# HGRN2 heads: in-order ACT and DVE beside PE, with a staged weight prefetch queue and reordered score work

A Trainium2 kernel in Tile, reviewed for correctness before it was run.

## The reference

~~~python
import math
import jax, jax.numpy as jnp
from jax import lax
import numpy as np
D_MODEL = 1024
BATCH = 1
SEQ = 512
DEPTH = 2
N_MIXERS = 2
N_SSD_LAYERS = (DEPTH + 1) // 2
N_HGRN_LAYERS = DEPTH // 2
SSD_EXPAND = 2
SSD_D_INNER = SSD_EXPAND * D_MODEL
SSD_HEAD_DIM = 64
SSD_N_HEADS = SSD_D_INNER // SSD_HEAD_DIM
SSD_N_GROUPS = 4
SSD_HEADS_PER_GROUP = SSD_N_HEADS // SSD_N_GROUPS
SSD_D_STATE = 128
SSD_CONV_WIDTH = 4
SSD_CHUNK = 128
SSD_BC_DIM = SSD_N_GROUPS * SSD_D_STATE
SSD_CONV_DIM = SSD_D_INNER + 2 * SSD_BC_DIM
SSD_IN_DIM = SSD_D_INNER + SSD_CONV_DIM + SSD_N_HEADS
HGRN_EXPAND = 128
HGRN_N_HEADS = D_MODEL // HGRN_EXPAND
HGRN_HEAD_V = D_MODEL // HGRN_N_HEADS
HGRN_CHUNK = 64
HGRN_IN_DIM = 4 * D_MODEL
D_FF = 4 * D_MODEL
PLE_DIM = 256
DEEPNORM_ALPHA = (2.0 * DEPTH) ** 0.25
DEEPNORM_BETA = (8.0 * DEPTH) ** -0.25
LN_EPS = 1e-5
RMS_EPS = 1e-5
kernel_name = "hybrid_ssd_hgrn2_deepnorm_trunk"
def layer_norm(x, g, b):
    xf = x.astype(jnp.float32)
    mu = jnp.mean(xf, axis=-1, keepdims=True)
    xc = xf - mu
    var = jnp.mean(xc * xc, axis=-1, keepdims=True)
    y = xc * lax.rsqrt(var + LN_EPS) * g.astype(jnp.float32) + b.astype(jnp.float32)
    return y.astype(x.dtype)
def rms_norm(x, w):
    xf = x.astype(jnp.float32)
    return xf * lax.rsqrt(jnp.mean(xf * xf, axis=-1, keepdims=True) + RMS_EPS) * w.astype(jnp.float32)
def causal_depthwise_conv(u, w, b):
    k, c = w.shape
    out = lax.conv_general_dilated(u, w[:, None, :].astype(u.dtype), window_strides=(1,),
                                   padding=[(k - 1, 0)], dimension_numbers=('NWC', 'WIO', 'NWC'),
                                   feature_group_count=c)
    return out + b
def segsum_exp(a):
    t = a.shape[-1]
    cs = jnp.cumsum(a, axis=-1)
    seg = cs[..., :, None] - cs[..., None, :]
    mask = jnp.tril(jnp.ones((t, t), dtype=bool))
    return jnp.exp(jnp.where(mask, seg, -jnp.inf))
def ssd_mixer(u, w_in, conv_w, conv_b, dt_bias, a_log, d_skip, norm_w, w_out):
    bsz, seq, _ = u.shape
    nc = seq // SSD_CHUNK
    g_, r_, p_, n_ = SSD_N_GROUPS, SSD_HEADS_PER_GROUP, SSD_HEAD_DIM, SSD_D_STATE
    zxbcdt = u @ w_in
    z, xbc, dt = jnp.split(zxbcdt, [SSD_D_INNER, SSD_D_INNER + SSD_CONV_DIM], axis=-1)
    xbc = jax.nn.silu(causal_depthwise_conv(xbc, conv_w, conv_b))
    xs, bm, cm = jnp.split(xbc, [SSD_D_INNER, SSD_D_INNER + SSD_BC_DIM], axis=-1)
    xs = xs.astype(jnp.float32).reshape(bsz, nc, SSD_CHUNK, g_, r_, p_)
    bm = bm.astype(jnp.float32).reshape(bsz, nc, SSD_CHUNK, g_, n_)
    cm = cm.astype(jnp.float32).reshape(bsz, nc, SSD_CHUNK, g_, n_)
    dt = jax.nn.softplus(dt.astype(jnp.float32) + dt_bias.astype(jnp.float32))
    a = -jnp.exp(a_log.astype(jnp.float32))
    dt = dt.reshape(bsz, nc, SSD_CHUNK, g_, r_)
    da = dt * a.reshape(g_, r_)
    xdt = xs * dt[..., None]
    a_cs = jnp.cumsum(da, axis=2)
    decay = segsum_exp(jnp.moveaxis(da, 2, -1))
    cb = jnp.einsum('bclgn,bcsgn->bcgls', cm, bm)
    y_diag = jnp.einsum('bcgls,bcgrls,bcsgrp->bclgrp', cb, decay, xdt)
    decay_to_end = jnp.exp(a_cs[:, :, -1:] - a_cs)
    states = jnp.einsum('bclgn,bclgr,bclgrp->bcgrpn', bm, decay_to_end, xdt)
    chunk_decay = jnp.exp(a_cs[:, :, -1])
    def step(h, inp):
        st, dec = inp
        return h * dec[..., None, None] + st, h
    h0 = jnp.zeros((bsz, g_, r_, p_, n_), jnp.float32)
    _, prev = lax.scan(step, h0, (jnp.moveaxis(states, 1, 0), jnp.moveaxis(chunk_decay, 1, 0)))
    prev = jnp.moveaxis(prev, 0, 1)
    y_off = jnp.einsum('bclgn,bcgrpn,bclgr->bclgrp', cm, prev, jnp.exp(a_cs))
    y = y_diag + y_off + d_skip.astype(jnp.float32).reshape(g_, r_)[:, :, None] * xs
    y = y.reshape(bsz, seq, SSD_D_INNER) * jax.nn.silu(z.astype(jnp.float32))
    y = rms_norm(y.reshape(bsz, seq, g_, SSD_D_INNER // g_), norm_w.reshape(g_, SSD_D_INNER // g_))
    y = y.reshape(bsz, seq, SSD_D_INNER).astype(u.dtype)
    return y @ w_out
def hgrn2_mixer(u, w_in, lb, norm_w, w_out):
    bsz, seq, _ = u.shape
    nc = seq // HGRN_CHUNK
    h_, k_dim, v_dim, c_ = HGRN_N_HEADS, HGRN_EXPAND, HGRN_HEAD_V, HGRN_CHUNK
    q, fz, v, g = jnp.split(u @ w_in, 4, axis=-1)
    fz = fz.astype(jnp.float32)
    lb = lb.astype(jnp.float32)
    log_f = jnp.logaddexp(jnp.log(lb), jnp.log1p(-lb) + jax.nn.log_sigmoid(fz))
    k = (1.0 - lb) * jax.nn.sigmoid(-fz)
    def chunked(t, d):
        return jnp.moveaxis(t.astype(jnp.float32).reshape(bsz, nc, c_, h_, d), 1, 0)
    qc, kc, vc = chunked(q, k_dim), chunked(k, k_dim), chunked(v, v_dim)
    b_cs = jnp.cumsum(chunked(log_f, k_dim), axis=2)
    mask = jnp.tril(jnp.ones((c_, c_), dtype=bool))[None, :, :, None, None]
    def step(s_prev, inp):
        q_, kk, v_, b_ = inp
        diff = b_[:, :, None] - b_[:, None, :]
        dec = jnp.exp(jnp.where(mask, diff, -jnp.inf))
        scores = jnp.einsum('blhk,bshk,blshk->bhls', q_, kk, dec)
        o = jnp.einsum('bhls,bshv->blhv', scores, v_) + jnp.einsum('blhk,bhkv->blhv', q_ * jnp.exp(b_), s_prev)
        b_last = b_[:, -1]
        s_new = jnp.exp(b_last)[..., None] * s_prev + jnp.einsum(
            'bshk,bshv->bhkv', kk * jnp.exp(b_last[:, None] - b_), v_)
        return s_new, o
    s0 = jnp.zeros((bsz, h_, k_dim, v_dim), jnp.float32)
    _, o = lax.scan(step, s0, (qc, kc, vc, b_cs))
    o = jnp.moveaxis(o, 0, 1).reshape(bsz, seq, h_, v_dim)
    o = rms_norm(o, norm_w).reshape(bsz, seq, D_MODEL) * jax.nn.silu(g.astype(jnp.float32))
    return o.astype(u.dtype) @ w_out
def sq_relu_mlp(h, w1, w2):
    a = jax.nn.relu(h @ w1)
    return (a * a) @ w2
def setup_inputs(seed: int = 0) -> dict:
    key = jax.random.key(seed)
    ks = jax.random.split(key, 20)
    f32 = jnp.float32
    nrm = lambda k, shape, s: jax.random.normal(k, shape, f32) * s
    x = jax.random.normal(ks[0], (BATCH, SEQ, D_MODEL), f32)
    p = jax.random.normal(ks[1], (DEPTH, BATCH, SEQ, PLE_DIM), f32)
    ssd_w_in = nrm(ks[2], (N_SSD_LAYERS, D_MODEL, SSD_IN_DIM), D_MODEL ** -0.5)
    ssd_conv_w = nrm(ks[3], (N_SSD_LAYERS, SSD_CONV_WIDTH, SSD_CONV_DIM), SSD_CONV_WIDTH ** -0.5)
    ssd_conv_b = nrm(ks[4], (N_SSD_LAYERS, SSD_CONV_DIM), 0.02)
    dt0 = jnp.exp(jax.random.uniform(ks[5], (N_SSD_LAYERS, SSD_N_HEADS), f32,
                                     math.log(1e-3), math.log(1e-1)))
    ssd_dt_bias = dt0 + jnp.log(-jnp.expm1(-dt0))
    ssd_a_log = jnp.log(jax.random.uniform(ks[6], (N_SSD_LAYERS, SSD_N_HEADS), f32, 1.0, 16.0))
    ssd_d = 1.0 + nrm(ks[7], (N_SSD_LAYERS, SSD_N_HEADS), 0.02)
    ssd_norm_w = 1.0 + nrm(ks[8], (N_SSD_LAYERS, SSD_D_INNER), 0.02)
    ssd_w_out = nrm(ks[9], (N_SSD_LAYERS, SSD_D_INNER, D_MODEL), SSD_D_INNER ** -0.5 * DEEPNORM_BETA)
    hgrn_w_in = nrm(ks[10], (N_HGRN_LAYERS, D_MODEL, HGRN_IN_DIM), D_MODEL ** -0.5)
    hgrn_lower_bounds = nrm(ks[11], (N_HGRN_LAYERS, D_MODEL), 0.1)
    hgrn_norm_w = 1.0 + nrm(ks[12], (N_HGRN_LAYERS, HGRN_HEAD_V), 0.02)
    hgrn_w_out = nrm(ks[13], (N_HGRN_LAYERS, D_MODEL, D_MODEL), D_MODEL ** -0.5 * DEEPNORM_BETA)
    ln_g = 1.0 + nrm(ks[14], (DEPTH, 2, D_MODEL), 0.02)
    ln_b = nrm(ks[15], (DEPTH, 2, D_MODEL), 0.02)
    mlp_w1 = nrm(ks[16], (DEPTH, D_MODEL, D_FF), D_MODEL ** -0.5)
    mlp_w2 = nrm(ks[17], (DEPTH, D_FF, D_MODEL), D_FF ** -0.5 * DEEPNORM_BETA)
    ple_w_proj = nrm(ks[18], (DEPTH, PLE_DIM, D_MODEL), PLE_DIM ** -0.5)
    ple_w_gate = nrm(ks[19], (DEPTH, D_MODEL, D_MODEL), D_MODEL ** -0.5)
    return {"x": x, "p": p, "ssd_w_in": ssd_w_in, "ssd_conv_w": ssd_conv_w, "ssd_conv_b": ssd_conv_b,
            "ssd_dt_bias": ssd_dt_bias, "ssd_a_log": ssd_a_log, "ssd_d": ssd_d, "ssd_norm_w": ssd_norm_w,
            "ssd_w_out": ssd_w_out, "hgrn_w_in": hgrn_w_in, "hgrn_lower_bounds": hgrn_lower_bounds,
            "hgrn_norm_w": hgrn_norm_w, "hgrn_w_out": hgrn_w_out, "ln_g": ln_g, "ln_b": ln_b,
            "mlp_w1": mlp_w1, "mlp_w2": mlp_w2, "ple_w_proj": ple_w_proj, "ple_w_gate": ple_w_gate}
def reference(x, p, ssd_w_in, ssd_conv_w, ssd_conv_b, ssd_dt_bias, ssd_a_log, ssd_d, ssd_norm_w,
              ssd_w_out, hgrn_w_in, hgrn_lower_bounds, hgrn_norm_w, hgrn_w_out, ln_g, ln_b,
              mlp_w1, mlp_w2, ple_w_proj, ple_w_gate):
    lbs = jnp.cumsum(jax.nn.softmax(hgrn_lower_bounds.astype(jnp.float32), axis=0), axis=0)
    lbs = lbs - lbs[0:1]
    for i in range(DEPTH):
        j = i // N_MIXERS
        if i % N_MIXERS == 0:
            mix = ssd_mixer(x, ssd_w_in[j], ssd_conv_w[j], ssd_conv_b[j], ssd_dt_bias[j], ssd_a_log[j],
                            ssd_d[j], ssd_norm_w[j], ssd_w_out[j])
        else:
            mix = hgrn2_mixer(x, hgrn_w_in[j], lbs[j], hgrn_norm_w[j], hgrn_w_out[j])
        h = layer_norm(DEEPNORM_ALPHA * x + mix, ln_g[i, 0], ln_b[i, 0])
        h = layer_norm(DEEPNORM_ALPHA * h + sq_relu_mlp(h, mlp_w1[i], mlp_w2[i]), ln_g[i, 1], ln_b[i, 1])
        x = h + jax.nn.sigmoid(h @ ple_w_gate[i]) * (p[i] @ ple_w_proj[i])
    return x
_drawn_inputs = setup_inputs
def setup_inputs(seed=0):
    import zlib
    import numpy as np
    out = dict(_drawn_inputs(seed))
    spreads = {}
    factors = {'ssd_conv_b': 6.429, 'ssd_d': 8.0, 'ssd_norm_w': 8.0, 'hgrn_norm_w': 8.0}
    for name, (base, spread) in spreads.items():
        noise = np.random.default_rng([zlib.crc32(name.encode()), seed]).standard_normal(out[name].shape)
        drawn = base * np.exp(spread * noise) if base else spread * noise
        out[name] = __import__('jax').numpy.asarray(drawn.astype(out[name].dtype))
    for name, factor in factors.items():
        out[name] = (out[name] * factor).astype(out[name].dtype)
    return out
~~~

## The kernel before

This version passed the check below.

Parts that the change does not touch are left out, as marked.

~~~python
from contextlib import ExitStack
import numpy as np
import concourse.bass as bass
from concourse import mybir
from concourse._compat import with_exitstack
F32 = mybir.dt.float32
F32R = mybir.dt.float32r
U8 = mybir.dt.uint8
AF = mybir.ActivationFunctionType
ALU = mybir.AluOpType
PSUM = bass.MemoryType.PSUM
P = 128
T = 512
NCH = 4
D = 1024
DI = 2048
NG = 4
FF = 4096
PLE = 256
ALPHA = 4.0 ** 0.25
EPS = 1e-5
LEAD = 100
RAWS = 3
FIRST = 1000
SOON = 40
EARLY = 60
PERIODS = ("TTTTTTTT",) + 3 * ("TTQTQTQTQTQTQTQ",) + ("QQQQQQQ",)
SUMS = (60, 300, 300, 300)
JOBS = "q2 q3 q4 q5 v2 q6 q7 v3 o".split()
FILL = (2.94, 1.15, 1.35, 1.95, 2.22)
VALUE_SUMS = 60
STEPS = (2.0, 2.0, 1.4, 1.33)
AHEAD = 6.0
LAST = 0.78
CONSTS = dict(ident=P, triu=P, eps=1, convw=96, convb=24, dskip=16, snw=16, dtc=2, hlb=8, hnw=1)
@with_exitstack
def trunk(ctx: ExitStack, tc, a):
    nc = tc.nc
    pool = lambda name, bufs, **kw: ctx.enter_context(tc.tile_pool(name=name, bufs=bufs, **kw))
    cpool = pool("consts", 1)
    raws = pool("raws", RAWS)
    whip = pool("whip", 6)
    wlop = pool("wlop", 6)
    b8 = pool("b8", 9)
    accp = pool("accp", 1)
    w4 = pool("w4", 2)
    sm = pool("sm", 2)
    pad = pool("pad", 1)
    psj = pool("psj", 4, space=PSUM)
    pst = pool("pst", 1, space=PSUM)
    psy = pool("psy", 1, space=PSUM)
    psm = pool("psm", 1, space=PSUM)
# ... lines 53 to 56 left out
    def mk(p, shape, tag, dt=F32, **kw):
        return p.tile(list(shape), dt, tag=tag, name=nm(tag), **kw)
# ... lines 59 to 61 left out
    mlp = dict(r=8, blk=2, sg=2)
    bufs = dict(ssd=dict(two, ss=2), mlp0=mlp, hgrn=dict(two, xs=4, sz=4, cv=4, y=2, pv=2, btok=2, sc=2, scb=2, qd=2), mlp1=mlp)
    phase = []
    def begin(name):
# ... lines 66 to 68 left out
        phase.append(tc.tile_pool(name=name, bufs=1, reuse_waits="tile"))
        phase.append(phase[0].__enter__())
        phase.reverse()
        phase.append(bufs[name])
    def tmp(tag, shape, dt=F32):
        return mk(phase[0], shape, tag, dt, bufs=phase[2].get(tag, 1))
    def bank(p, tag):
        return mk(p, [P, T], tag)
    def bc(ap, axis, n):
        v = ap.unsqueeze(axis)
        shape = list(v.shape)
        shape[axis] = n
        return v.to_broadcast(shape)
    def unit(src, lead=LEAD):
        n = src.shape[1]
        with tc.high_priority(offset=lead):
            raw = mk(raws, [P, 1024], "raw")
            nc.sync.dma_start(raw[:, :n], src)
        return split(raw[:, :n], lead)
    def split(f, lead=LEAD):
        n = f.shape[1]
        with tc.high_priority(offset=lead):
            hi = mk(whip, [P, 1024], "whi", F32R)
            nc.scalar.copy(hi[:, :n], f)
            lo = mk(wlop, [P, 1024], "wlo", F32R)
            nc.vector.tensor_sub(lo[:, :n], f, f32(hi[:, :n]))
        return hi, lo
    def mm3(out, sh, sl, mh, ml, start, stop, **kw):
        nc.tensor.matmul(out, sh, mh, start=start, stop=False, **kw)
        nc.tensor.matmul(out, sh, ml, start=False, stop=False, **kw)
        nc.tensor.matmul(out, sl, mh, start=False, stop=stop, **kw)
    class Split:
        def __init__(self, n):
            self.hi = [mk(b8, [P, 4, T], "b8", F32R) for _ in range((n + 3) // 4)]
            self.lo = [mk(b8, [P, 4, T], "b8", F32R) for _ in range((n + 3) // 4)]
        def h(self, k, sl=slice(0, T)):
            return self.hi[k // 4][:, k % 4, sl]
        def l(self, k, sl=slice(0, T)):
            return self.lo[k // 4][:, k % 4, sl]
    def project(src, xs, ps, m=P, tok=slice(0, T)):
        hi, lo = src
        for k in range(8):
            c = slice(k * m, (k + 1) * m)
            mm3(ps[:m, tok], hi[:, c], lo[:, c], xs.h(k, tok), xs.l(k, tok), k == 0, k == 7)
    nc.gpsimd.memset(mk(pad, [P, 16], "pad"), 0.0)
    begin("ssd")
    acc = mk(accp, [P, NCH, D], "acc")
    with tc.high_priority(offset=FIRST):
        idle = tmp("sq", [P, T])
        nc.vector.memset(idle, 0.0)
# ... lines 119 to 122 left out
    four = [(mk(whip, [P, 2, T], "whi", F32R), mk(wlop, [P, 2, T], "wlo", F32R)) for _ in range(4)]
    with tc.high_priority(offset=FIRST):
        slots = [acc[:, k, :].rearrange("p (a t) -> p a t", a=2) for k in range(4)]
        slots += [mk(w4, [P, 2, T], "ab"[k % 2]) for k in range(4)]
        for k in range(8):
            nc.sync.dma_start(slots[k], a["xw"][k])
            if k == 3:
                dtw = mk(raws, [P, 1024], "raw")
                nc.sync.dma_start(dtw[:, :256], a["wdt"])
        for k in range(8):
            hi, lo = (v[:, k % 2, :] for v in four[k // 2])
            (nc.scalar.copy if k else nc.vector.tensor_copy)(x_s.h(k), slots[k][:, 0, :])
            nc.vector.tensor_sub(x_s.l(k), slots[k][:, 0, :], f32(x_s.h(k)))
            for i in range(0, T, T if k else 256):
                cs = slice(i, i + (T if k else 256))
                nc.scalar.copy(hi[:, cs], slots[k][:, 1, cs])
                nc.vector.tensor_sub(lo[:, cs], slots[k][:, 1, cs], f32(hi[:, cs]))
    cst = mk(cpool, [P, sum(CONSTS.values())], "cst")
    nc.sync.dma_start(cst, a["cst"])
    cols, at = {}, 0
    for name, n in CONSTS.items():
# ... lines 144 to 155 left out
    def ln_params(i):
        g = mk(w4, [P, D], "a")
        b = mk(w4, [P, D], "b")
        nc.sync.dma_start(g, a["ln"][2 * i : 2 * i + 1, :].to_broadcast([P, D]))
        nc.sync.dma_start(b, a["ln"][2 * i + 1 : 2 * i + 2, :].to_broadcast([P, D]))
        return g, b
    def layer_norm(i, c, gb, sums=None):
# ... lines 163 to 185 left out
    def transpose_split(src, dst, c):
        sl = slice(c * P, (c + 1) * P)
        for q in range(2):
# ... lines 189 to 192 left out
            v = pt.rearrange("p (j t) -> p j t", j=4)
            h = dst.hi[q][:, :, sl]
            with tc.high_priority(offset=SOON):
                nc.scalar.copy(h, v)
                nc.vector.tensor_sub(dst.lo[q][:, :, sl], v, f32(h))
            yield
    def out_part(units, n, xs, c, h, first, scale, last=False, sums=None):
        sl = slice(c * P, (c + 1) * P)
        ps = bank(psj, "pj")
        for k in range(n):
            hi, lo = units[k // 2]
            ks = slice((k % 2) * 512, (k % 2 + 1) * 512)
            mm3(ps, xs.h(k, sl), xs.l(k, sl), hi[:, ks], lo[:, ks], k == 0, k == n - 1)
        d = acc[:, c, h * 512 : (h + 1) * 512]
        with tc.high_priority(offset=SOON if last else 0):
            if scale is not None:
                nc.vector.scalar_tensor_tensor(d, ps, scale[:, c : c + 1], d, ALU.mult, ALU.add)
            elif first:
                nc.vector.scalar_tensor_tensor(d, d, ALPHA, ps, ALU.mult, ALU.add)
            elif sums is not None:
                nc.vector.tensor_tensor_reduce(d, ps, d, 1.0, 0.0, ALU.add, ALU.add, sums[:, c, h : h + 1])
            else:
                nc.vector.tensor_add(d, ps, d)
    def out_project(w, xs, first, after=None, turned=None, sums=None, scale=None):
        if after is not None:
            units = [unit(w[i]) for i in range(4)]
            for c in range(NCH):
                for h in range(2):
                    out_part(units[2 * h : 2 * h + 2], 4, xs, c, h, first, scale, True, sums)
                after(c)
                for _ in turned(c):
                    pass
        else:
            for h in range(2):
                units = [unit(w[2 * h + i]) for i in range(2)]
                for c in range(NCH):
                    out_part(units, 4, xs, c, h, first, scale)
    def norm(i):
        gb = ln_params(i)
        h_s = Split(8)
        sums = mk(sm, [P, NCH, 2], "lnsum") if i else None
        def chunk(c):
            with tc.high_priority(offset=SOON if c < 2 or i % 2 == 0 else 0):
                layer_norm(i, c, gb, sums)
        return h_s, chunk, lambda c: transpose_split(acc[:, c, :], h_s, c), sums
    def half_blocks(blk, z0, z1, p):
        ks = slice(2 * p, 2 * p + 2)
        a11, a12, a21, a22 = z0[:, :, 256:], z1[:, :, 256:], z0[:, :, :256], z1[:, :, :256]
        def put(name, f):
            hi, lo = blk[name][:, 0, ks, :], blk[name][:, 1, ks, :]
            nc.scalar.copy(hi, f)
            nc.vector.tensor_sub(lo, f, f32(hi))
        put("a11", a11)
        put("a22", a22)
# ... lines 247 to 255 left out
    def weight_sums(w, lead, eng=nc.vector):
        t = [[None, None] for _ in range(4)]
        def load(i, u, src):
            t[i][u] = tmp("r", [P, 1024])
            nc.sync.dma_start(t[i][u], src)
        with tc.high_priority(offset=lead):
            for u in range(2):
                load(0, u, w[0][1][u])
# ... lines 264 to 272 left out
    def block_product(w, blk, lead, first, after=None, turns=None, sums=None):
# ... lines 274 to 276 left out
        def product(x, f, name, start, i, j, turns=None):
            us = [split(v) if f in (t1, t2, t3, t4) else unit(v) for v in f]
            if start:
                banks[name] = [bank(psy, "py%d" % c) if name == "x" else bank(psj, "pj") for c in range(2)]
            t = blk[x]
            for c in range(2):
                ps = banks[name][c]
                sl = slice(c * P, (c + 1) * P)
                for k in range(4):
                    hi, lo = us[k // 2]
                    ks = slice((k % 2) * 512, (k % 2 + 1) * 512)
                    w_ = hi[:, ks], lo[:, ks]
                    mm3(ps, t[:, 0, k, sl], t[:, 1, k, sl], *w_, start and k == 0, k == 3, skip_group_check=True)
                    if turns and (c, k) in ((0, 3), (1, 1)):
                        next(turns)
                d = acc[:, 2 - 2 * i + c, j * 512 : (j + 1) * 512]
                with tc.high_priority(offset=SOON if after else 0):
                    if after and f in (w[1][0], t1, t4, w[1][1]):
                        nc.vector.tensor_tensor_reduce(
                            d, ps, d, 1.0, 0.0, ALU.add, ALU.add, sums[:, 2 - 2 * i + c, j : j + 1]
# ... lines 297 to 309 left out
        for f in (p1, p7, p6, p4, p5, p2, p3) if after else (p1, p2, p6, p7, p5, p4, p3):
            f()
            if after and f is p5:
                after(0), after(1)
            if after and f is p3:
                after(2), after(3)
            yield
# ... lines 317 to 425 left out
    def values4(xs, rows, late):
# ... lines 427 to 430 left out
        def put(f):
            t = mk(b8, [P, 2, 4, 256], "b8", F32R)
            nc.scalar.copy(t[:, 0], f)
            nc.vector.tensor_sub(t[:, 1], f, f32(t[:, 0]))
            return lambda k, c: tuple(t[:, i, k, c * P : (c + 1) * P] for i in range(2))
# ... lines 436 to 438 left out
        def product(x, us, banks, start, drain):
            for c in range(2):
                for k in range(4):
                    hi, lo = us[k // 2]
                    ks = slice(k % 2 * T, (k % 2 + 1) * T)
                    mm3(banks[c], *x(k, c), hi[:, ks], lo[:, ks], start and k == 0, k == 3, skip_group_check=True)
                with tc.high_priority(offset=SOON):
                    drain(c, banks[c])
        def first(i, j):
            return lambda c, ps: nc.scalar.copy(res[j][i][:, c], ps)
        def more(i, j):
            return lambda c, ps: nc.vector.tensor_add(res[j][i][:, c], ps, res[j][i][:, c])
        pair = lambda: [bank(psj, "pj") for _ in range(2)]
        sums = lambda t: [split(v) for v in t]
        x, z, y = [bank(psy, "py%d" % c) for c in range(2)], pair(), pair()
        with tc.high_priority(offset=EARLY):
            nc.vector.tensor_sub(a11, a11, a21)
            s3 = put(a11)
        product(part(0, 0), [unit(v) for v in w[0][0]], x, True, first(0, 0))
        for f in late:
            f()
        product(part(0, 1), [unit(v) for v in w[1][0]], z, True, more(0, 0))
        nc.vector.tensor_add(a21, a21, a22)
        nc.vector.tensor_sub(a22, a22, a11)
# ... lines 463 to 469 left out
        product(s1, sums(t1), x, False, more(1, 1))
        product(s4, [unit(v) for v in w[1][1]], x, False, first(0, 1))
        for j in range(2):
            for i in range(2):
# ... lines 474 to 523 left out
    for c in range(NCH):
        nc.sync.dma_start(csd[:, c * P : (c + 1) * P], cs[32 * c : 32 * c + 32])
    wt = row("sz")
    nc.scalar.activation(wt, cs, AF.Exp, scale=-1.0, bias=cs[:, P - 1 : P])
# ... lines 528 to 543 left out
    def projected(i):
        if i < 4:
            return first[i]
        ps = bank(psj, "pj")
        project(unit(wssd[i - 4]), x_s, ps)
        return ps
    def bc_group(g):
        bcm = []
        for which in range(2):
            ps = projected(10 * g + which)
            t = tmp(("bm", "cm")[which], [P, T])
            conv_silu(ps, 16 + 4 * which + g, t)
            bcm.append(t)
        return bcm
    def bc_prep(bcm):
# ... lines 559 to 562 left out
        btok = tmp("btok", [P, 3, P])
        nc.scalar.copy(btok, pt[:, : 3 * P].rearrange("p (c n) -> p c n", c=3))
        pc = bank(psy, "py0")
        for c in range(NCH):
            sl = slice(c * P, (c + 1) * P)
            nc.tensor.matmul(pc[:, sl], bm[:, sl], cm[:, sl], start=True, stop=True)
        cbm = tmp("cbm", [P, T])
        nc.vector.tensor_mul(
            cbm.rearrange("p (c l) -> p c l", c=NCH), pc.rearrange("p (c l) -> p c l", c=NCH), bc(triu, 1, NCH)
        )
        return btok, cbm, cm
# ... lines 574 to 584 left out
    def core(j, xs, sz, y, toks, btok, cbm, cm, ss=None):
        dt_tok, w_tok, cs_tok = toks
        csb = mk(w4, [P, 2, T], "a")
        nc.sync.dma_start(csb, bass.AP(tensor=csd.tensor, offset=csd.offset + 2 * j * T, ap=[[0, P], [T, 2], [1, T]]))
        pt = bank(pst, "pt")
        for c in range(NCH):
# ... lines 591 to 596 left out
        xw = tmp("xw", [P, 3, 2, 64])
        nc.vector.tensor_mul(xw, ptv[:, 0:3], bc(w_tok[:, 0:3, hs], 3, 64))
        nc.vector.tensor_mul(xdt4, ptv, bc(dt_tok[:, :, hs], 3, 64))
        pst_ = bank(psm, "pm")
        for c in range(3):
# ... lines 602 to 609 left out
        for c in range(1, 3):
            nc.vector.tensor_mul(pv[:, c], pv[:, c - 1], bc(cd[:, :, c], 2, 64))
            nc.vector.tensor_add(pv[:, c], stv[:, c], pv[:, c])
        m = mk(w4, [P, 2, T], "b")
# ... lines 614 to 619 left out
        nc.scalar.activation(m, m, AF.Exp)
        nc.vector.tensor_mul(m, m, bc(cbm, 1, 2))
        ecs = tmp("ecs", [P, 3 * P])
        for r in range(2):
# ... lines 624 to 672 left out
    for j in range(17):
        nbcm = bc_group(j // 4) if j % 4 == 0 and j < 16 else None
        cur = xz(j) if j < 16 else None
        if j == 4:
            nc.sync.dma_start(acc, a["x"])
            for c in range(NCH):
                nc.vector.tensor_scalar(acc[:, c, :], acc[:, c, :], ALPHA, None, ALU.mult)
        if pend is not None:
            i = j - 1
            if i % 4 == 0:
# ... lines 683 to 685 left out
            y = tmp("y", [P, T])
            due = bool(outs) and (i % 4 == 1 or i == 15) and i != 13
            ri = core(i, *pend, y, toks, *prep, outs[0][2] if due else None)
            w = snw[:, i : i + 1]
# ... lines 690 to 692 left out
            if i % 4 == 3:
                outs.append((i // 4, ys, ss))
            if due:
                ssd_out(*outs.pop(0)[:2], ri)
        if nbcm is not None:
            bcm = nbcm
        pend = cur
    h_s, *after = norm(0)
    g, s, ss = outs.pop(0)
    ssd_out(g, s, rms_group(ss), *after)
    begin("mlp0")
    x_s, rows, late = mlp_and_gate(0, h_s, False)
    made = {}
    with tc.manual_schedule(engines={mybir.EngineType.PE}):
        values4(x_s, rows, late)
    begin("hgrn")
    lmask = mk(cpool, [P, 8, 32], "lmask", U8)
    lmf = mk(raws, [P, 1024], "raw")[:, :256].rearrange("p (m l) -> p m l", m=8)
    nc.sync.dma_start(lmf, a["lmask"])
    nc.vector.tensor_copy(lmask, lmf)
    scs = [tmp("sc", [P, NCH, P]) for _ in range(2)]
    scbs = [tmp("scb", [P, NCH, 32]) for _ in range(2)]
    for t in scs + scbs:
        nc.gpsimd.memset(t, 0.0)
    lb0 = mk(cpool, [P, 8], "lb0")
    nc.vector.tensor_sub(lb0, hlb, hlb)
    nc.scalar.activation(lb0, lb0, AF.Exp)
    lbr = mk(cpool, [P, 8], "lbr")
    nc.vector.reciprocal(lbr, lb0)
    nc.vector.tensor_mul(lb0, lb0, lbr)
    lb = mk(cpool, [P, 8], "lb")
    nc.vector.tensor_sub(lb, lb0, lb0)
    lbc = mk(cpool, [P, 8], "lbc")
    nc.vector.tensor_scalar(lbc, lb, -1.0, 1.0, ALU.mult, ALU.add)
    def vg(i):
        pss = {}
        units = []
        res = [mk(w4, [P, 2, T], "ab"[half]) for half in range(2)]
        for j, c in ((j, c) for j in range(4) for c in range(NCH)):
            if j == len(units):
                units.append(unit(a["whvg"][4 * i + j]))
            if j == 0:
                pss[c] = bank(psj, "pj")
            hi, lo = units[j]
            sl = slice(c * P, (c + 1) * P)
            for k in range(2):
                ks = slice(k * 512, (k + 1) * 512)
                x = x_s.h(2 * j + k, sl), x_s.l(2 * j + k, sl)
                mm3(pss[c], *x, hi[:, ks], lo[:, ks], j + k == 0, j == 3 and k == 1)
                yield 0.65
            if j == 3:
                nc.scalar.copy(res[c // 2][:, c % 2], pss[c])
        for r in res:
            nc.scalar.activation(r[:, :, 256:], r[:, :, 256:], AF.Silu)
        made["vg", i] = res
    def qf(h):
        ps = []
        for w in range(2):
            hi, lo = unit(a["whq"][2 * h + w])
            ps.append(bank(psj, "pj"))
            for k in range(8):
                c = slice(k * P, (k + 1) * P)
                mm3(ps[w], hi[:, c], lo[:, c], x_s.h(k), x_s.l(k), k == 0, k == 7)
                yield 0.65
            if w == 0:
                q = tmp("xs", [P, T])
                nc.scalar.copy(q, ps[0])
        f = tmp("sz", [P, T])
        nc.scalar.activation(f, ps[1], AF.Sigmoid)
        nc.scalar.activation(f, f, AF.Identity, scale=lbc[:, h : h + 1], bias=lb[:, h : h + 1])
        kk = tmp("cv", [P, T])
        nc.scalar.activation(kk, ps[1], AF.Sigmoid, scale=-1.0)
        nc.scalar.activation(kk, kk, AF.Copy, scale=lbc[:, h : h + 1])
        made["qf", h] = q, f, kk
    def out0():
        for h in range(2):
            units = [unit(a["who"][2 * h + i]) for i in range(2)]
            for c in range(NCH):
                sl = slice(c * P, (c + 1) * P)
                ps = bank(psj, "pj")
                for k in range(4):
                    hi, lo = units[k // 2]
                    ks = slice((k % 2) * 512, (k % 2 + 1) * 512)
                    mm3(ps, halves[0].h(k, sl), halves[0].l(k, sl), hi[:, ks], lo[:, ks], k == 0, k == 3)
                    yield 0.65
                d = acc[:, c, h * 512 : (h + 1) * 512]
                nc.vector.scalar_tensor_tensor(d, d, ALPHA, ps, ALU.mult, ALU.add)
    def background():
        yield from qf(0)
        yield from qf(1)
        for job in JOBS:
            yield from {"v": vg, "q": qf}[job[0]](int(job[1])) if job != "o" else out0()
    bg = background()
    credit = [0.0]
    def need(*key):
        while key not in made:
            next(bg)
        return made[key]
    def fill(n):
        credit[0] += n
        while credit[0] > 0:
            n = next(bg, None)
            if n is None:
                return
            credit[0] -= n
    def blocks32(t):
        return t.rearrange("p (b u) -> p b u", u=32)
    def enter_heads(h0):
        R = range(2)
        q, f, kk = ([need("qf", h0 + r)[n] for r in R] for n in range(3))
        near = [tmp("qd", [P, T // 32, 88]) for r in R]
        qd = [t[:, :, 32:64] for t in near]
        for r in R:
            nc.vector.tensor_mul(qd[r], blocks32(q[r]), blocks32(f[r]))
            tc.keep_in_program_order(nc.scalar.copy(near[r][:, :, :32], blocks32(q[r])))
        made["core", h0] = q, f, kk, near, qd
    def hcore(h0, s, i0):
        R = range(2)
        if h0 == 0:
            enter_heads(0)
        q, f, kk, near, qd = made.pop(("core", h0))
        py = lambda r: bank(psy, "py%d" % r)
        tokens = lambda c, b: (slice(b, b + 32), slice(c * P + b, c * P + b + 32))
        def distant(r, u):
            sv = qd[r].rearrange("p k (s f u) -> p k s f u", f=4, u=u)
            tv = tot[r].rearrange("p (k s f) -> p k s f", k=T // 32, f=4)
            v2 = near[r][:, :, 64:80].rearrange("p k (s t u) -> p k s t u", t=2, u=u)
            v3 = near[r][:, :, 80:].rearrange("p k (s u) -> p k s u", u=u)
            for t in range(2):
                nc.vector.tensor_mul(v2[:, :, :, t], sv[:, :, :, 2 + t], bc(tv[:, :, :, 1 + t], 3, u))
            nc.vector.tensor_mul(v3, v2[:, :, :, 1], bc(tv[:, :, :, 1], 3, u))
        tot = f
        tots = [tmp("y", [P, T]) for r in R]
        toff = 0
        wide = {0: 0, 2: 32}
        keep = lambda to, mask, pc: nc.vector.copy_predicated(to, bc(mask, 1, NCH), pc)
        byblock = lambda t: t.rearrange("p (c b u) -> p c b u", c=NCH, u=32)
        for m in range(5):
            half = 1 << m
            if m in wide:
                pcs = [py(r) for r in R]
                for r in R:
                    distant(r, half)
            for r in R:
                if m not in wide and m < 4:
                    continue
                n = 88 - wide[m] if m in wide else 16
                for c in range(NCH):
                    for b in range(0, P, 32):
                        bs, ts = tokens(c, b)
                        if m in wide:
                            at, qs = n * c, near[r][:, ts.start // 32, wide[m] :]
                        else:
                            at, qs = 224 + n * c, qd[r][:, ts.start + 16 : ts.stop]
                        nc.tensor.matmul(pcs[r][bs, at : at + n], kk[r][:, ts], qs, start=True, stop=True)
            nb = T // (2 * half)
            nt = []
            for r in R:
                kv = kk[r].rearrange("p (b two u) -> p b two u", two=2, u=half)
                tv = tot[r].rearrange("p (b two) -> p b two", two=2)
                nc.vector.tensor_mul(kv[:, :, 0, :], kv[:, :, 0, :], bc(tv[:, :, 1], 2, half))
                if m < 4:
                    old = qd[r].rearrange("p k (s two u) -> p k s two u", two=2, u=half)
                    new = old if m < 3 else q[r].rearrange("p (k s two u) -> p k s two u", k=T // 32, two=2, u=half)
                    ta = tot[r].rearrange("p (k s two) -> p k s two", k=T // 32, two=2)[:, :, :, 0]
                    nc.vector.tensor_mul(new[:, :, :, 1], old[:, :, :, 1], bc(ta, 3, half))
                    if m == 3:
                        nc.scalar.copy(new[:, :, :, 0], old[:, :, :, 0])
                        qd[r] = q[r]
                else:
                    qv = qd[r].rearrange("p (b two u) -> p b two u", two=2, u=half)
                    nc.vector.tensor_mul(qv[:, :, 1, :], qv[:, :, 1, :], bc(tv[:, :, 0], 2, half))
                nt.append(tots[r][:, toff : toff + nb])
                nc.vector.tensor_mul(nt[r], tv[:, :, 0], tv[:, :, 1])
            toff += nb
            tot = nt
            if m == 4:
                far = [t.rearrange("p k l -> p (k l)")[:, : 96 * NCH].rearrange("p (c d u) -> p c d u", c=NCH, u=32) for t in near]
                for r in R:
                    qv, tv = byblock(qd[r]), tot[r].rearrange("p (c b) -> p c b", c=NCH)
                    nc.vector.tensor_mul(far[r][:, :, :2], qv[:, :, 2:], bc(tv[:, :, 1:3], 3, 32))
                    nc.vector.tensor_mul(far[r][:, :, 2], far[r][:, :, 1], bc(tv[:, :, 1], 2, 32))
            for r in R:
                sc, scb, pc = scs[r], scbs[r], pcs[r]
                if m in wide:
                    n = 88 - wide[m]
                    u = half
                    pc = pc[:, : n * NCH].rearrange("p (c l) -> p c l", c=NCH)
                    if m == 0:
                        keep(scb, lmask[:, 0], pc[:, :, :32])
                    pc = pc[:, :, 32 - wide[m] :]
                    m0 = 1 + 3 * (m // 2)
                    keep(scb, lmask[:, m0], pc[:, :, :32])
                    sv = scb.rearrange("p c (s f u) -> p c s f u", f=4, u=u)
                    mv = lmask.rearrange("p m (s f u) -> p m s f u", f=4, u=u)
                    v2 = pc[:, :, 32:48].rearrange("p c (s t u) -> p c s t u", t=2, u=u)
                    for t in range(2):
                        keep(sv[:, :, :, 2 + t], mv[:, m0 + 1, :, 2 + t], v2[:, :, :, t])
                    keep(sv[:, :, :, 3], mv[:, m0 + 2, :, 3], pc[:, :, 48:].rearrange("p c (s u) -> p c s u", u=u))
                elif m == 4:
                    pc = pc[:, 224:288].rearrange("p (c l) -> p c l", c=NCH)
                    keep(scb[:, :, 16:], lmask[:, 7, 16:], pc)
                    for b in range(0, P, 32):
                        bs = slice(b, b + 32)
                        nc.scalar.copy(sc[bs, :, bs], scb[bs])
            if m not in wide:
                yield FILL[0] * STEPS[m // 2]
        row = lambda k, odd: 32 * (3 - k if odd else k)
        first = lambda k: 288 + 128 * (k == 2)
        runs = [[(0, 0), (0, 2)], [(1, 0), (1, 2), (2, 1), (2, 3)], [(2, 0), (2, 2), (1, 1), (1, 3)], [(0, 1), (0, 3)]]
        runs = [[(k, c, b) for k, c in run for b in range(k + 1, 4)] for run in runs]
        for r in R:
            qv = byblock(qd[r])
            for group in zip(*runs):
                for k, c, b in group:
                    g, at, s0 = row(k, c % 2), first(k) + 32 * ((3 - k) * (c // 2) + b - k - 1), c * P + 32 * k
                    qs = qv[:, c, b] if b == k + 1 else far[r][:, c, 2 if k == 0 and b == 3 else b - 2]
                    nc.tensor.matmul(pcs[r][g : g + 32, at : at + 32], kk[r][:, s0 : s0 + 32], qs, start=True, stop=True)
        nt = []
        for r in R:
            kv, tv = byblock(kk[r]), tot[r].rearrange("p (c b) -> p c b", c=NCH)
            wv = tots[r][:, toff : toff + 2 * NCH].rearrange("p (c b) -> p c b", c=NCH)
            nt.append(tots[r][:, toff + 2 * NCH : toff + 3 * NCH])
            nc.vector.tensor_mul(wv[:, :, 1], tv[:, :, 2], tv[:, :, 3])
            nc.vector.tensor_mul(wv[:, :, 0], tv[:, :, 1], wv[:, :, 1])
            nc.vector.tensor_mul(kv[:, :, :2], kv[:, :, :2], bc(wv, 3, 32))
            nc.vector.tensor_mul(kv[:, :, 2], kv[:, :, 2], bc(tv[:, :, 3], 2, 32))
            nc.vector.tensor_mul(nt[r], tv[:, :, 0], wv[:, :, 0])
        heads = [t.rearrange("p (c b) -> p c b", c=NCH)[:, :, 0] for t in tot]
        tot = nt
        def settle(r):
            qv = byblock(qd[r])
            nc.vector.tensor_mul(qv[:, :, 1], qv[:, :, 1], bc(heads[r], 2, 32))
            nc.vector.tensor_mul(qv[:, :, 2:], far[r][:, :, 0::2], bc(bc(heads[r], 2, 2), 3, 32))
            for k in range(3):
                for odd in range(2):
                    g, n = row(k, odd), 96 - 32 * k
                    pc = pcs[r][g : g + 32, first(k) : first(k) + 2 * n].rearrange("p (c l) -> p c l", c=2)
                    nc.scalar.copy(scs[r][32 * k : 32 * k + 32, odd::2, 32 * (k + 1) :], pc)
        yield FILL[0] * STEPS[3]
        kt = []
        for r in R:
            pt = bank(pst, "pt")
            for c in range(3):
                nc.tensor.transpose(pt[:, c * P : (c + 1) * P], kk[r][:, c * P : (c + 1) * P], ident)
            kt.append(tmp("btok", [P, 3, P]))
            nc.scalar.copy(kt[r], pt[:, : 3 * P].rearrange("p (c k) -> p c k", c=3))
            settle(1 - r)
            yield FILL[1]
        res = need("vg", h0 // 2)
        v = lambda c, r: res[c // 2][:, c % 2, r * P : (r + 1) * P]
        sg = lambda c, r: res[c // 2][:, c % 2, 256 + r * P : 256 + (r + 1) * P]
        sv = []
        for r in R:
            pss = py(1) if r else bank(psm, "pm")
            for c in range(3):
                nc.tensor.matmul(pss[:, c * P : (c + 1) * P], kt[r][:, c, :], v(c, r), start=True, stop=True)
            sv.append(tmp("pv", [P, 3, P]))
            nc.scalar.copy(sv[r][:, 0], pss[:, 0:P])
            for c in range(1, 3):
                nc.vector.scalar_tensor_tensor(
                    sv[r][:, c], sv[r][:, c - 1], tot[r][:, c : c + 1], pss[:, c * P : (c + 1) * P], ALU.mult, ALU.add
                )
            yield FILL[2]
        if h0 < 6:
            enter_heads(h0 + 2)
        os = []
        for r in R:
            po = py(r)
            for c in range(NCH):
                sl = slice(c * P, (c + 1) * P)
                nc.tensor.matmul(po[:, sl], scs[r][:, c, :], v(c, r), start=True, stop=c == 0)
                if c:
                    nc.tensor.matmul(po[:, sl], qd[r][:, sl], sv[r][:, c - 1, :], start=False, stop=True)
            ms = mk(sm, [P, NCH], "hms")
            o = tmp("cbm", [P, NCH, P])
            for c in range(NCH):
                nc.scalar.activation(o[:, c, :], po[:, c * P : (c + 1) * P], AF.Square, accum_out=ms[:, c : c + 1])
            nc.scalar.activation(ms, ms, AF.Sqrt, scale=1.0 / P, bias=eps)
            ri = mk(sm, [P, NCH], "hri")
            nc.vector.reciprocal(ri, ms)
            for c in range(NCH):
                nc.vector.scalar_tensor_tensor(
                    o[:, c, :], po[:, c * P : (c + 1) * P], ri[:, c : c + 1], sg(c, r), ALU.mult, ALU.mult
                )
            os.append(o)
            yield FILL[3]
        for r in R:
            pt = bank(pst, "pt")
            for c in range(NCH):
                nc.tensor.transpose(pt[:, c * P : (c + 1) * P], os[r][:, c, :], ident)
            nc.scalar.activation(s.h(i0 + r), pt, AF.Copy, scale=hnw[:, 0:1])
            nc.vector.scalar_tensor_tensor(s.l(i0 + r), pt, hnw[:, 0:1], f32(s.h(i0 + r)), ALU.mult, ALU.subtract)
            yield FILL[4]
    halves = []
    with tc.manual_schedule(engines={mybir.EngineType.PE}):
        for h in range(0, 8, 2):
            if h % 4 == 0:
                halves.append(Split(4))
            if h == 0:
                need("qf", 1)
                fill(AHEAD)
            scale = 1.0 if h < 6 else LAST
            for n in hcore(h, halves[-1], h % 4):
                fill(n * scale)
        for _ in bg:
            pass
    h_s, *after = norm(2)
    out_project(a["who"][4:8], halves[1], False, *after)
    begin("mlp1")
    mlp_and_gate(1, h_s, True)
    phase[1].__exit__(None, None, None)
def _levels():
    i = np.arange(P)
    out = np.zeros((P, 8, 32), np.float32)
    s, l = i[:, None] % 32, i[None, :32]
    out[:, 0, :] = s == l
    for n, u in ((1, 1), (4, 4)):
        for d in range(3):
# ... lines 1012 to 1032 left out
def kernel(**inputs):
# ... lines 1034 to 1052 left out
    dtc = np.tile(np.stack([g["ssd_dt_bias"][0], g["ssd_a_log"][0]], axis=1), (4, 1))
# ... lines 1054 to 1066 left out
    arrays = {
# ... lines 1068 to 1071 left out
        "wso": _tiles_g(g["ssd_w_out"][0]),
        "whq": np.stack([t[h] for h in range(8) for t in (tq, tf)]),
        "whvg": _tiles_vg(hv, hg),
        "who": _tiles_g(g["hgrn_w_out"][0]),
        "cst": np.concatenate([consts[n] for n in CONSTS], axis=1),
        "lmask": _levels(),
# ... lines 1078 to 1087 left out
    for name, v in arrays.items():
        v = np.ascontiguousarray(v)
        feeds[f"in_{name}"] = v
        args[name] = nc.dram_tensor(f"in_{name}", v.shape, mybir.dt.from_np(v.dtype), kind="ExternalInput").ap()
    args["csd"] = nc.dram_tensor("csd", (32, T), F32).ap()
    args["out"] = nc.dram_tensor("out_0", (T, D), F32, kind="ExternalOutput").ap()
    with _tile.TileContext(nc) as tc:
        trunk(tc, args)
    r = _run(nc, [feeds], core_ids=[0])
    return r.results[0]["out_0"].reshape(1, T, D)
~~~

## The change

The change makes ScalarE and VectorE follow program order alongside TensorE through the HGRN2 head loop, so that the hand-laid interleaving of head work and background projections holds on all three engines. Weight loads and their hi/lo splits move into a small queue: `lift` starts a DMA, `feed` splits a landed tile at chosen points, and `take` hands it to the next projection, with at most `READY` pairs waiting. The distant-block products are computed earlier, in `enter_heads` and at the end of level 1. The masked score copies of levels 0 and 2 move one level later, so in-order VectorE does not stall on their fresh matmuls.

~~~diff
--- before.py
+++ after.py
@@ -30,8 +30,9 @@
 FILL = (2.94, 1.15, 1.35, 1.95, 2.22)
 VALUE_SUMS = 60
 STEPS = (2.0, 2.0, 1.4, 1.33)
 AHEAD = 6.0
+READY = 4
 LAST = 0.78
 CONSTS = dict(ident=P, triu=P, eps=1, convw=96, convb=24, dskip=16, snw=16, dtc=2, hlb=8, hnw=1)
 @with_exitstack
 def trunk(ctx: ExitStack, tc, a):
@@ -723,15 +724,32 @@
     lb = mk(cpool, [P, 8], "lb")
     nc.vector.tensor_sub(lb, lb0, lb0)
     lbc = mk(cpool, [P, 8], "lbc")
     nc.vector.tensor_scalar(lbc, lb, -1.0, 1.0, ALU.mult, ALU.add)
+    sources = []
+    raised, ready = [], []
+    def lift():
+        if sources:
+            raw = mk(raws, [P, 1024], "raw")
+            with tc.high_priority(offset=LEAD):
+                nc.sync.dma_start(raw, sources.pop(0))
+            raised.append(raw)
+    def feed(n=1):
+        while n and raised and len(ready) < READY:
+            ready.append(split(raised.pop(0), 0))
+            lift()
+            n -= 1
+    def take():
+        if not ready:
+            feed()
+        return ready.pop(0)
     def vg(i):
         pss = {}
         units = []
         res = [mk(w4, [P, 2, T], "ab"[half]) for half in range(2)]
         for j, c in ((j, c) for j in range(4) for c in range(NCH)):
             if j == len(units):
-                units.append(unit(a["whvg"][4 * i + j]))
+                units.append(take())
             if j == 0:
                 pss[c] = bank(psj, "pj")
             hi, lo = units[j]
             sl = slice(c * P, (c + 1) * P)
@@ -747,9 +765,9 @@
         made["vg", i] = res
     def qf(h):
         ps = []
         for w in range(2):
-            hi, lo = unit(a["whq"][2 * h + w])
+            hi, lo = take()
             ps.append(bank(psj, "pj"))
             for k in range(8):
                 c = slice(k * P, (k + 1) * P)
                 mm3(ps[w], hi[:, c], lo[:, c], x_s.h(k), x_s.l(k), k == 0, k == 7)
@@ -765,9 +783,9 @@
         nc.scalar.activation(kk, kk, AF.Copy, scale=lbc[:, h : h + 1])
         made["qf", h] = q, f, kk
     def out0():
         for h in range(2):
-            units = [unit(a["who"][2 * h + i]) for i in range(2)]
+            units = [take() for i in range(2)]
             for c in range(NCH):
                 sl = slice(c * P, (c + 1) * P)
                 ps = bank(psj, "pj")
                 for k in range(4):
@@ -776,8 +794,11 @@
                     mm3(ps, halves[0].h(k, sl), halves[0].l(k, sl), hi[:, ks], lo[:, ks], k == 0, k == 3)
                     yield 0.65
                 d = acc[:, c, h * 512 : (h + 1) * 512]
                 nc.vector.scalar_tensor_tensor(d, d, ALPHA, ps, ALU.mult, ALU.add)
+    for job in ["q0", "q1"] + JOBS:
+        name, n = {"v": ("whvg", 4), "q": ("whq", 2), "o": ("who", 4)}[job[0]]
+        sources += [a[name][n * int(job[1:] or 0) + j] for j in range(n)]
     def background():
         yield from qf(0)
         yield from qf(1)
         for job in JOBS:
@@ -796,32 +817,32 @@
                 return
             credit[0] -= n
     def blocks32(t):
         return t.rearrange("p (b u) -> p b u", u=32)
+    def distant(near, qd, tot, u):
+        sv = qd.rearrange("p k (s f u) -> p k s f u", f=4, u=u)
+        tv = tot.rearrange("p (k s f) -> p k s f", k=T // 32, f=4)
+        v2 = near[:, :, 64:80].rearrange("p k (s t u) -> p k s t u", t=2, u=u)
+        v3 = near[:, :, 80:].rearrange("p k (s u) -> p k s u", u=u)
+        for t in range(2):
+            nc.vector.tensor_mul(v2[:, :, :, t], sv[:, :, :, 2 + t], bc(tv[:, :, :, 1 + t], 3, u))
+        nc.vector.tensor_mul(v3, v2[:, :, :, 1], bc(tv[:, :, :, 1], 3, u))
     def enter_heads(h0):
         R = range(2)
         q, f, kk = ([need("qf", h0 + r)[n] for r in R] for n in range(3))
         near = [tmp("qd", [P, T // 32, 88]) for r in R]
         qd = [t[:, :, 32:64] for t in near]
         for r in R:
             nc.vector.tensor_mul(qd[r], blocks32(q[r]), blocks32(f[r]))
-            tc.keep_in_program_order(nc.scalar.copy(near[r][:, :, :32], blocks32(q[r])))
+            distant(near[r], qd[r], f[r], 1)
+        for r in R:
+            nc.scalar.copy(near[r][:, :, :32], blocks32(q[r]))
         made["core", h0] = q, f, kk, near, qd
     def hcore(h0, s, i0):
         R = range(2)
-        if h0 == 0:
-            enter_heads(0)
         q, f, kk, near, qd = made.pop(("core", h0))
         py = lambda r: bank(psy, "py%d" % r)
         tokens = lambda c, b: (slice(b, b + 32), slice(c * P + b, c * P + b + 32))
-        def distant(r, u):
-            sv = qd[r].rearrange("p k (s f u) -> p k s f u", f=4, u=u)
-            tv = tot[r].rearrange("p (k s f) -> p k s f", k=T // 32, f=4)
-            v2 = near[r][:, :, 64:80].rearrange("p k (s t u) -> p k s t u", t=2, u=u)
-            v3 = near[r][:, :, 80:].rearrange("p k (s u) -> p k s u", u=u)
-            for t in range(2):
-                nc.vector.tensor_mul(v2[:, :, :, t], sv[:, :, :, 2 + t], bc(tv[:, :, :, 1 + t], 3, u))
-            nc.vector.tensor_mul(v3, v2[:, :, :, 1], bc(tv[:, :, :, 1], 3, u))
         tot = f
         tots = [tmp("y", [P, T]) for r in R]
         toff = 0
         wide = {0: 0, 2: 32}
@@ -830,10 +851,8 @@
         for m in range(5):
             half = 1 << m
             if m in wide:
                 pcs = [py(r) for r in R]
-                for r in R:
-                    distant(r, half)
             for r in R:
                 if m not in wide and m < 4:
                     continue
                 n = 88 - wide[m] if m in wide else 16
@@ -871,18 +890,22 @@
                 for r in R:
                     qv, tv = byblock(qd[r]), tot[r].rearrange("p (c b) -> p c b", c=NCH)
                     nc.vector.tensor_mul(far[r][:, :, :2], qv[:, :, 2:], bc(tv[:, :, 1:3], 3, 32))
                     nc.vector.tensor_mul(far[r][:, :, 2], far[r][:, :, 1], bc(tv[:, :, 1], 2, 32))
-            for r in R:
+            if m == 1:
+                for r in R:
+                    distant(near[r], qd[r], tot[r], 4)
+            for r in R if m not in wide else ():
                 sc, scb, pc = scs[r], scbs[r], pcs[r]
-                if m in wide:
-                    n = 88 - wide[m]
-                    u = half
+                if m < 4:
+                    w = m - 1
+                    n = 88 - wide[w]
+                    u = 1 << w
                     pc = pc[:, : n * NCH].rearrange("p (c l) -> p c l", c=NCH)
-                    if m == 0:
+                    if w == 0:
                         keep(scb, lmask[:, 0], pc[:, :, :32])
-                    pc = pc[:, :, 32 - wide[m] :]
-                    m0 = 1 + 3 * (m // 2)
+                    pc = pc[:, :, 32 - wide[w] :]
+                    m0 = 1 + 3 * (w // 2)
                     keep(scb, lmask[:, m0], pc[:, :, :32])
                     sv = scb.rearrange("p c (s f u) -> p c s f u", f=4, u=u)
                     mv = lmask.rearrange("p m (s f u) -> p m s f u", f=4, u=u)
                     v2 = pc[:, :, 32:48].rearrange("p c (s t u) -> p c s t u", t=2, u=u)
@@ -895,8 +918,9 @@
                     for b in range(0, P, 32):
                         bs = slice(b, b + 32)
                         nc.scalar.copy(sc[bs, :, bs], scb[bs])
             if m not in wide:
+                feed()
                 yield FILL[0] * STEPS[m // 2]
         row = lambda k, odd: 32 * (3 - k if odd else k)
         first = lambda k: 288 + 128 * (k == 2)
         runs = [[(0, 0), (0, 2)], [(1, 0), (1, 2), (2, 1), (2, 3)], [(2, 0), (2, 2), (1, 1), (1, 3)], [(0, 1), (0, 3)]]
@@ -937,8 +961,10 @@
                 nc.tensor.transpose(pt[:, c * P : (c + 1) * P], kk[r][:, c * P : (c + 1) * P], ident)
             kt.append(tmp("btok", [P, 3, P]))
             nc.scalar.copy(kt[r], pt[:, : 3 * P].rearrange("p (c k) -> p c k", c=3))
             settle(1 - r)
+            if r:
+                feed()
             yield FILL[1]
         res = need("vg", h0 // 2)
         v = lambda c, r: res[c // 2][:, c % 2, r * P : (r + 1) * P]
         sg = lambda c, r: res[c // 2][:, c % 2, 256 + r * P : 256 + (r + 1) * P]
@@ -955,8 +981,9 @@
                 )
             yield FILL[2]
         if h0 < 6:
             enter_heads(h0 + 2)
+        feed()
         os = []
         for r in R:
             po = py(r)
             for c in range(NCH):
@@ -982,16 +1009,20 @@
             for c in range(NCH):
                 nc.tensor.transpose(pt[:, c * P : (c + 1) * P], os[r][:, c, :], ident)
             nc.scalar.activation(s.h(i0 + r), pt, AF.Copy, scale=hnw[:, 0:1])
             nc.vector.scalar_tensor_tensor(s.l(i0 + r), pt, hnw[:, 0:1], f32(s.h(i0 + r)), ALU.mult, ALU.subtract)
+            feed()
             yield FILL[4]
     halves = []
-    with tc.manual_schedule(engines={mybir.EngineType.PE}):
+    with tc.manual_schedule(engines={mybir.EngineType.PE, mybir.EngineType.Activation, mybir.EngineType.DVE}):
+        for _ in range(RAWS):
+            lift()
+        feed(3)
         for h in range(0, 8, 2):
             if h % 4 == 0:
                 halves.append(Split(4))
             if h == 0:
-                need("qf", 1)
+                enter_heads(0)
                 fill(AHEAD)
             scale = 1.0 if h < 6 else LAST
             for n in hcore(h, halves[-1], h % 4):
                 fill(n * scale)
~~~

## The check

The check is the build for the chip, then a run in the instruction-level simulator with its race detector on. The run must end, and the outputs must be finite and agree with the reference within bounds. The ways it can end:

A. it passes
B. a data race: two accesses to the same memory (SBUF, PSUM or DRAM) that nothing orders, a PSUM bank conflict among them
C. a semaphore race: a wait that different increments can meet, or an increment or clear that is not ordered with a wait and can change what the wait sees
D. deadlock or hang: instructions wait on each other for ever, whether the build finds the cycle, the simulator stops, or the run times out
E. NaN or inf turns up in an output or on the way
F. wrong values: finite, but they differ from the reference by more than the check allows
G. a read of memory that was never written or still holds another tile's data, or an access out of bounds
H. the build refuses the kernel: no space, an operand or instruction that the hardware rules do not allow, or a check of the builder such as low-precision accumulation
I. the chip stops the program with an error

## The review, before the run

The main risk is the new set `engines={PE, Activation, DVE}`. With three engines in program order, any instruction on them that needs a slot freed by later work closes a cycle if that work is, or needs, something placed behind it on its own engine. Each rotating tag therefore needs a count at the point where its next tile is first written.

**Weight queue.**
- `sources` holds 16 `whq`, 8 `whvg` and 4 `who` tiles, in the order of `q0 q1` plus `JOBS`. That is exactly the order in which `take()` consumes them. All are 1024 wide, matching `raw`.
- `raws` has 3 slots and three `lift`s are outstanding. Each later `lift` follows the `split` that reads the oldest one.
- For `whip`/`wlop`, at most 4 pairs are ready and `out0` holds 2 more, so 6 of 6 slots. A new split happens only with at most 3 ready. This is safe.

**Moved score work.**
- The `keep` calls for `w = m - 1` run at m=1 and m=3, before `pcs` is replaced at m=2 and before the m=4 matmuls write columns 224 and up. The widths 88·4 = 352 and 56·4 = 224 are unchanged.
- `distant(..., 4)` after m=1 sees the same `tot` and `qd` as the old call at the start of m=2.
- The `near` tiles (tag `qd`, 2 slots) have their last use in `settle`, before `enter_heads(h0 + 2)`. This is safe.

**Tags written by `qf`: `xs`, `sz` and `cv`, 4 slots each.** This place deserves the least trust. The background yields 0.65 per step, 16 steps per `qf`.
- `enter_heads(0)` runs the generator until `("qf", 1)` is made, which leaves it at the first step of q2.
- `fill(6.0)` adds 10 steps.
- `hcore(0)` then yields 2.94·2.0, 2.94·2.0, 2.94·1.4 and 2.94·1.33, in total 19.786. Credit so far is 25.786.
- 25.786/0.65 = 39.67, so 40 steps have been taken and the generator stands at step 41 counted from q2. Steps 1–16 are q2, 17–32 are q3 and 33–48 are q4.
- Step 41 is the ninth of q4. The resume after the eighth has emitted `q = tmp("xs", [P, T])` and `nc.scalar.copy(q, ps[0])`.

So q4's ScalarE copy is placed right after the `yield FILL[0] * STEPS[3]`, before the `kt` transposes. The four `xs` slots then hold q0 and q1, which are live as `qd[r] = q[r]` since m=3, and q2 and q3, which `enter_heads(2)` still has to read.

The earliest release is q0, after `nc.tensor.matmul(po[:, sl], qd[r][:, sl], sv[r][:, c - 1, :], ...)`. That matmul needs `sv`, which needs `nc.scalar.copy(kt[r], ...)`. The score matmuls beside it need `settle`'s `nc.scalar.copy(scs[r]...)`. All of these ScalarE copies come after q4's copy in program order.

The cycle is: q4 copy waits for the q0 slot, which waits for the PE output matmul, which waits for the `kt`/`scs` copies, which sit behind the q4 copy on ScalarE. Before the change only PE was held in order, so ScalarE could run `kt` and `settle` first while q4's bank waited among the four `psj` banks.

The other tags clear at this point. f0 (`sz`) is dead after level 0. kk4 is written at step 49, after the `kt` transposes have read kk0. q5's copy at step 57 needs head-loop credit above 29.75, reached only after both output matmuls. The v2 results in `w4` first appear at step 91, beyond `hcore(0)`.

**Races, uninitialised reads, numerics.** Tile generates the semaphores. The arithmetic is unchanged and no new unwritten region is read.

The only escape would be a manual schedule that still lets ScalarE pass a blocked instruction. Removing `keep_in_program_order` from the `near` copy suggests that it does not. The slot scheduler should find the cycle during the build.

A 9%, B 1%, C 1%, D 84%, E 1%, F 1%, G 1%, H 2%, I 0%.

Forecast: D.

## The result

The version deadlocked.

~~~text
DeadlockException: Deadlock detected!
Tile raw_1205_7275 (needed by I-7276, InstDMACopy from kernel.py::734) is waiting for a slot of tag 'raw' of pool 'raws' (bufs=3); all of that tag's slots are held by raw_1185_6985, raw_1193_7081, raw_1198_7169.
Tile xs_1202_7269 (needed by I-7270, InstTensorCopy from kernel.py::777) is waiting for a slot of tag 'xs' of pool 'hgrn' (bufs=4); all of that tag's slots are held by xs_1156_6759, xs_1161_6817, xs_1174_6899, xs_1194_7095.
If the tiles on a line above must be live at the same time, raise bufs= for their tag or give some of them another tag.
  line 1125, in kernel: with _tile.TileContext(nc) as tc:
~~~

## The repair

A later version passed the same check. Against the failing version:

~~~diff
--- before.py
+++ after.py
@@ -20,19 +20,19 @@
 ALPHA = 4.0 ** 0.25
 EPS = 1e-5
 LEAD = 100
 RAWS = 3
 FIRST = 1000
 SOON = 40
 EARLY = 60
 PERIODS = ("TTTTTTTT",) + 3 * ("TTQTQTQTQTQTQTQ",) + ("QQQQQQQ",)
 SUMS = (60, 300, 300, 300)
-JOBS = "q2 q3 q4 q5 v2 q6 q7 v3 o".split()
+JOBS = "q2 q3 v2 q4 q5 q6 q7 v3 o".split()
 FILL = (2.94, 1.15, 1.35, 1.95, 2.22)
 VALUE_SUMS = 60
 STEPS = (2.0, 2.0, 1.4, 1.33)
 AHEAD = 6.0
 READY = 4
 LAST = 0.78
 CONSTS = dict(ident=P, triu=P, eps=1, convw=96, convb=24, dskip=16, snw=16, dtc=2, hlb=8, hnw=1)
 @with_exitstack
 def trunk(ctx: ExitStack, tc, a):
~~~

## Why

**Code order.** The waiter is the fifth `xs` tile. `qf` is the only code shown that takes `xs` in the `hgrn` phase, once per head, so the four holders are q0 to q3 in order and `xs_1202_7269` is q4. Line 777 is `nc.scalar.copy(q, ps[0])`.

Each background step costs 0.65. After `enter_heads(0)` the generator stands at step 1 of q2. Steps 1–16 are q2, 17–32 q3 and 33–48 q4.

Up to `yield FILL[0] * STEPS[3]` in the first `hcore`, the credit is 6.0 + 5.88 + 5.88 + 4.116 + 3.9102 = 25.786. That buys 40 steps, so the generator stops at step 41. Reaching it emits q4's copy.

That copy therefore precedes, in code, `nc.scalar.copy(kt[r], ...)`, both `settle` calls, the `sv` copies and the `po` matmuls.

**The holders.** q0 and q1 became `qd[r] = q[r]` at m=3, and their last readers are the `po` matmuls. q2 and q3 are first read by `enter_heads(2)`, which also stands after the waiter. So every last reader stands after the waiter.

**The cycle.**
- q4's copy waits for a slot.
- The slots of q0 and q1 wait for the `po` matmuls.
- Those need `scs` and `sv`, filled in part by ScalarE copies placed after q4's copy.
- The new `engines=` set keeps ScalarE in order, so these copies cannot pass it.

The old version's `engines=` set held only PE.

**The `raw` line follows from this.** At q4's second `take()` the `ready` list is empty: the feeds at m=1, 3 and 4 each put in one pair, and each was taken. So `take` calls `feed`, which emits a split and then a `lift`.

The numbers agree. Between `xs_1202_7269` and `raw_1205_7275` lie exactly two tiles (1203, 1204), `hi` and `lo`. The last three lifts, at m=1, 3 and 4, made `raw_1185_6985`, `raw_1193_7081` and `raw_1198_7169`. The split due to read the oldest sits behind the blocked copy on ScalarE, so its slot stays held and the DMA of line 734 waits. The matmuls of q4's second half need that split too, so in-order PE also stops before the `kt` transposes.

**The repair.** It changes only `JOBS`, moving `v2` ahead of `q4 q5`. `v2` has 32 steps, so q4 becomes steps 65–80 and its copy arrives at step 73. The whole first `hcore` ends with credit 39.126, at step 62. Step 73 is reached in the second `hcore`, at m=3's yield, after the last readers of q0 and q1.

q6, which needs the slot of q2 or q3, has its copy at step 105. That is reached after both `po` groups of heads 2 and 3. `sources` is built from `JOBS`, so the weight order follows by itself.

This is a cure: the writer moves behind the readers it waits for, with `xs=4` and the in-order engines unchanged. It holds for these values of `AHEAD`, `FILL` and `STEPS`; other values would need a recount. The rest of the repair diff is context.

**Not settled.** The tool prints two slot waits. The edges through ScalarE and PE order are read from the code. That `manual_schedule` never lets a blocked instruction be passed is inferred from its use and the result. No run shows whether a fifth `xs` slot, or ordering fewer engines, would also do (not run).

## On a chip

The build stops, so no program exists to run on a chip. Were the same order and slot waits emitted, ScalarE would wait for ever and the kernel would hang: the Trainium skill's "PSUM — Partial Sum Buffer" page says ScalarE's queue is strict FIFO, and its "Debugging Trainium Hangs" page lists an unsatisfiable set of waits as a cause of hangs. The cycle itself is read from the code; no chip run is shown.

## The review in hindsight

The review was right in letter and cause. The deciding step was to turn the fill credits into steps: "25.786/0.65 = 39.67, so 40 steps have been taken and the generator stands at step 41". It then placed q4's copy before the `kt` and `settle` copies that free q0. The tool's `xs` line names that very copy and four held slots.

One gap is real, though it changed nothing. The review closed the weight queue with "A new split happens only with at most 3 ready. This is safe." The slot count is right. It did not carry the step count into the queue, where `ready` is empty at q4's second `take()`. That puts a split and a `lift` right behind the blocked copy, and explains the `raw` line as a consequence. It also shows that PE stops as well, waiting for that split.

## What to carry to other kernels

When an engine that was free to reorder is put into program order, recount every rotating tag: for each new tile, find the last use of the tile whose slot it takes, and check that this use and all it depends on come earlier in code. Where emission is driven by a credit or step counter, work out with numbers where each write falls. If a deadlock report names several waits, look for the one whose holders' readers stand behind another blocked instruction; a wait of that kind may be only a consequence. Moving the early producer later can remove the cycle without more slots.
